# A change to a kernel

A Trainium2 kernel in Tile. Each change is traced through the code before it is run; then its result is given, and at the end why.

## The inputs

From the reference program:

~~~python
D_MODEL = 2048
BATCH = 1
SEQ = 512
DEPTH = 1
GRID_W = 64
CTX_LEN = 256
HG_HEADS = 8
HG_DK = 128
HG_DV = 128
HG_WIDTH = HG_HEADS * HG_DV
HG_CHUNK = 32
ATT_HEADS = 8
ATT_KV_HEADS = 2
HEAD_DIM = 128
ATT_WIDTH = ATT_HEADS * HEAD_DIM
WINDOW = 128
ATT_BLOCK = 128
ROPE_THETA = 10000.0
D_MIX = HG_WIDTH + ATT_WIDTH
HG_COLS = 3 * HG_HEADS * HG_DK + 2 * HG_HEADS * HG_DV
ATT_COLS = (ATT_HEADS + 2 * ATT_KV_HEADS) * HEAD_DIM
IN_COLS = HG_COLS + ATT_COLS
D_FF = ((8 * D_MODEL + 3 * 256 - 1) // (3 * 256)) * 256
N_MOD = 6
RMS_EPS = 1e-6
NEG_INF = -1e30
LB_SLACK = 1.0
kernel_name = "hymba_style_hgrn2_window_gqa_dit_block"
_drawn_inputs = setup_inputs
def setup_inputs(seed: int = 0) -> dict:
    key = jax.random.key(seed)
    ks = jax.random.split(key, 17)
    nrm = lambda k, shape, s: s * jax.random.normal(k, shape, jnp.float32)
    hg_lb = nrm(ks[9], (DEPTH + 1, 2, HG_HEADS * HG_DK), 0.1).at[DEPTH].add(LB_SLACK)
    return {
        "x": nrm(ks[0], (BATCH, SEQ, D_MODEL), 1.0),
        "c": nrm(ks[1], (BATCH, D_MODEL), 1.0),
        "ctx": nrm(ks[2], (BATCH, CTX_LEN, D_MODEL), 1.0),
        "c_ctx": nrm(ks[3], (D_MODEL,), 1.0),
        "w_mod": nrm(ks[4], (DEPTH, D_MODEL, N_MOD * D_MODEL), 0.5 * D_MODEL ** -0.5),
        "b_mod": nrm(ks[5], (DEPTH, N_MOD * D_MODEL), 0.01),
        "norm_mix_g": 1.0 + nrm(ks[6], (DEPTH, D_MODEL), 0.05),
        "norm_ffn_g": 1.0 + nrm(ks[7], (DEPTH, D_MODEL), 0.05),
        "w_in": nrm(ks[8], (DEPTH, D_MODEL, IN_COLS), D_MODEL ** -0.5),
        "hg_lb": hg_lb,
        "hg_norm_g": 1.0 + nrm(ks[10], (DEPTH, HG_DV), 0.05),
        "q_norm_g": 1.0 + nrm(ks[11], (DEPTH, HEAD_DIM), 0.05),
        "k_norm_g": 1.0 + nrm(ks[12], (DEPTH, HEAD_DIM), 0.05),
        "attn_sink": nrm(ks[13], (DEPTH, ATT_HEADS), 1.0),
        "w_out": nrm(ks[14], (DEPTH, D_MIX, D_MODEL), D_MIX ** -0.5),
        "w_gate_up": nrm(ks[15], (DEPTH, D_MODEL, 2 * D_FF), D_MODEL ** -0.5),
        "w_down": nrm(ks[16], (DEPTH, D_FF, D_MODEL), D_FF ** -0.5),
    }
def setup_inputs(seed=0):
    import zlib
    import numpy as np
    out = dict(_drawn_inputs(seed))
    spreads = {}
    factors = {'ctx': 4.188,
     'b_mod': 5.477,
     'norm_mix_g': 5.85,
     'norm_ffn_g': 3.647,
     'hg_norm_g': 6.611,
     'q_norm_g': 8.0,
     'k_norm_g': 8.0,
     'attn_sink': 8.0}
    for name, (base, spread) in spreads.items():
        noise = np.random.default_rng([zlib.crc32(name.encode()), seed]).standard_normal(out[name].shape)
        drawn = base * np.exp(spread * noise) if base else spread * noise
        out[name] = __import__('jax').numpy.asarray(drawn.astype(out[name].dtype))
    for name, factor in factors.items():
        out[name] = (out[name] * factor).astype(out[name].dtype)
    return out
~~~

## The kernel

This version passes the check below. Parts that the changes do not touch are left out, as marked.

~~~python
import math
from contextlib import ExitStack
import concourse.bass as bass
import concourse.tile as tile
from concourse import mybir
from concourse._compat import with_exitstack
from concourse.masks import make_identity
F32 = mybir.dt.float32
F32R = mybir.dt.float32r
I32 = mybir.dt.int32
U8 = mybir.dt.uint8
AF = mybir.ActivationFunctionType
# ... lines 13 to 15 left out
P = 128
D = 2048
KC = D // P
T = 512
NT = T // P
C = 256
NTC = C // P
HD = 128
D_FF = 5632
EPS = 1e-6
SCALE = HD ** -0.5
W_COLS = 512
COL_Q, COL_FF, COL_FB, COL_I, COL_G, COL_AQ, COL_KV = 0, 1024, 2048, 3072, 4096, 5120, 6144
# ... lines 29 to 35 stand in the diff
    strict = None
    def __init__(self):
        self.clk = dict.fromkeys(("pe", "dve", "act", "pool", "sp", "dma"), 0.0)
        self.wr, self.rd, self.slot, self.rings = {}, {}, {}, {}
    @staticmethod
    def span(ap):
        dims = list(ap.ap)
        lo = ap.offset
        if str(ap.space) != bass.MemoryType.DRAM:
            lo, dims = lo % max(dims[0][0], 1), dims[1:]
        return lo, lo + sum(abs(st) * (n - 1) for st, n in dims) + 1
    def last(self, table, ap, skip=None):
        lo, hi = self.span(ap)
        return max((e for a, b, e, eng in table.get(ap.tensor.name, ()) if a < hi and lo < b and eng != skip),
                   default=-1.0)
    def ready(self, aps):
        return max((self.last(self.wr, ap) for ap in aps), default=-1.0) + self.LAT
    def note(self, table, ap, end, eng):
        lo, hi = self.span(ap)
        t = table.setdefault(ap.tensor.name, [])
        t[:] = [x for x in t if not (lo <= x[0] and x[1] <= hi and (x[3] == eng or table is self.wr))]
        t.append((lo, hi, end, eng))
    def tile(self, pool, shape, dt, tag, name, bufs):
        t = pool.tile(shape, dt, tag=tag, name=name, bufs=bufs)
        self.slot[t.tensor.name] = (self.rings.setdefault((id(pool), tag), []), bufs)
        return t
    def used(self, name):
        return max([e for t in (self.wr, self.rd) for _, _, e, _ in t.get(name, ())], default=-1.0)
    def start(self, eng, outs, ins):
        s = self.clk[eng]
        for ap in ins:
            s = max(s, self.last(self.wr, ap) + self.LAT)
        for ap in outs:
            s = max(s, self.last(self.wr, ap, "pe" if eng == "pe" else None) + self.LAT,
                    self.last(self.rd, ap, eng) + self.LAT)
            name = ap.tensor.name
            if name in self.slot:
                ring, bufs = self.slot.pop(name)
                if len(ring) >= bufs:
                    old = min(ring, key=self.used)
                    ring.remove(old)
                    s = max(s, self.used(old) + self.LAT)
                    self.wr.pop(old, None), self.rd.pop(old, None)
                ring.append(name)
# ... lines 80 to 94 left out
class Timed:
    def __init__(self, engine, name, est):
        self.engine, self.name, self.est, self.table = engine, name, est, None
    def __getattr__(self, op):
        f = getattr(self.engine, op)
        def call(*a, **k):
            if op == "dma_start":
                self.est.dma(self.name, a[0], a[1])
            else:
                aps = [x for x in (*a, *k.values()) if hasattr(x, "tensor") and x is not a[0]]
                outs = [a[0]] + [k[x] for x in ("accum_out",) if k.get(x) is not None]
# ... lines 106 to 111 left out
    def cost(self, op, a, k):
        size = lambda ap: math.prod(ap.shape[1:])
        n = size(a[0])
        if self.name == "pe":
# ... lines 116 to 118 left out
            if k.get("tile_position") is not None:
                return max(0.214, n * 0.00168) * 0.4
            return max(0.107, n * 0.000422) if a[2].dtype == F32R else max(0.214, n * 0.00168)
        if self.name == "act":
# ... lines 123 to 125 left out
            if func in (AF.Sigmoid, AF.Exp, AF.Silu):
# ... lines 127 to 141 left out
def tile_block(ctx: ExitStack, tc: tile.TileContext, x, c, ctx_in, c_ctx, w_mod, b_mod, norm_mix_g,
# ... lines 143 to 145 left out
    est = Estimate()
# ... lines 147 to 150 left out
    w_mod, b_mod, w_in, w_out = w_mod[0], b_mod[0], w_in[0], w_out[0]
    w_gate_up, w_down = w_gate_up[0], w_down[0]
    psum = ctx.enter_context(tc.tile_pool(name="psum", bufs=1, space=PSUM))
    const = ctx.enter_context(tc.tile_pool(name="const", bufs=1))
    dram = ctx.enter_context(tc.tile_pool(name="dram", bufs=1, space=bass.MemoryType.DRAM))
    def mm_bank():
        return est.tile(psum, [P, 512], F32, "mm", "mm", 4)
    def aux_bank():
        return est.tile(psum, [P, 512], F32, "aux", "aux", 4)
    mix_d = dram.tile([D, T], F32, name="mix_d")
# ... lines 161 to 164 left out
    gtm_d = dram.tile([1, D], F32, name="gtm_d")
    gtf_d = dram.tile([1, D], F32, name="gtf_d")
    x1_d = dram.tile([T, D], F32, name="x1_d")
    y_d = dram.tile([T, D], F32, name="y_d")
    sf_d = dram.tile([2 * N_UP, 7, P, SC], F32R, name="sf_d")
# ... lines 170 to 179 left out
    def rsqrt(tmp, v, shape, tag, eng=None, bufs=2):
        eng = eng or pool
        y = est.tile(tmp, shape, F32, tag + "y", "rs_y", bufs)
        t = est.tile(tmp, shape, F32, tag + "t", "rs_t", bufs)
        dve.tensor_scalar(y.bitcast(I32), v.bitcast(I32), 1, None, op0=ALU.arith_shift_right)
        dve.tensor_scalar(y.bitcast(I32), y.bitcast(I32), -1.0, RSQRT_SEED, op0=ALU.mult, op1=ALU.add)
        for _ in range(3):
# ... lines 187 to 192 left out
    rows_src = [
        [("c", c.rearrange("o (j p) -> (o j) p", p=P)), ("cc", c_ctx.rearrange("(j p) -> j p", p=P))],
        [("bsh", b_mod[0:D].rearrange("(j p) -> j p", p=P)),
         ("bsc", b_mod[D:2 * D].rearrange("(j p) -> j p", p=P)),
         ("gm", norm_mix_g.rearrange("o (j p) -> (o j) p", p=P))],
        [("lb0", hg_lb[0].rearrange("e (j p) -> (e j) p", p=P)),
         ("lb1", hg_lb[1].rearrange("e (j p) -> (e j) p", p=P)),
         ("bsh2", b_mod[3 * D:4 * D].rearrange("(j p) -> j p", p=P)),
         ("bsc2", b_mod[4 * D:5 * D].rearrange("(j p) -> j p", p=P)),
# ... lines 202 to 215 left out
    def turn_cols(base, n, r):
        ps = aux_bank()
# ... lines 218 to 223 left out
    c_col = const.tile([P, 32], F32, name="c_col")
    lbc = const.tile([P, 16], F32, name="lbc")
    lb1m = const.tile([P, 16], F32, name="lb1m")
    def lower_bounds(lt):
# ... lines 228 to 232 left out
        dve.tensor_tensor(e0, a0, mx, op=ALU.subtract)
        dve.tensor_tensor(e1, a1, mx, op=ALU.subtract)
# ... lines 235 to 240 left out
    ab2 = const.tile([P, 2, KC], F32, name="ab2")
    def mm3(ps, a, b, start, stop, first=None):
        first = start if first is None else first
        pe.matmul(ps, a[0], b[0], start=first, stop=False, skip_group_check=True)
        pe.matmul(ps, a[0], b[1], start=False, stop=False, skip_group_check=True)
        pe.matmul(ps, a[1], b[0], start=False, stop=stop, skip_group_check=True)
    def split(dst_hi, dst_lo, src):
        act.activation(dst_hi, src, AF.Copy)
        dve.tensor_tensor(dst_lo, src, dst_hi.bitcast(F32), op=ALU.subtract)
    class Weights:
        def __init__(self, wp, b_raw, b_hl, look, queue):
            self.queue = queue
            self.wp, self.b_raw, self.b_hl, self.look = wp, b_raw, b_hl, look
            self.src, self.raw, self.hl, self.parts = [], [], [], []
            self.n = 0
        def add(self, w, rows, c0, N, G):
            S = 512 // N
            for i in range(0, len(rows), G):
                r0 = rows[i] * P
                for g in range(0, G, S):
                    self.parts.append((len(self.src), g, S, N))
                self.src.append((w[r0:r0 + G * P, c0:c0 + N].rearrange("(g p) n -> p g n", p=P), G, N))
        def load(self, upto):
            while len(self.raw) < min(upto, len(self.src)):
# ... lines 265 to 267 left out
                self.raw.append(raw)
        def ahead(self, upto):
            while len(self.hl) < min(upto, len(self.parts)):
                i, g, S, N = self.parts[len(self.hl)]
                self.load(i + self.b_raw)
                hi = est.tile(self.wp, [P, S, N], F32R, "wh", "wh", self.b_hl)
                lo = est.tile(self.wp, [P, S, N], F32R, "wl", "wl", self.b_hl)
                split(hi, lo, self.raw[i][:, g:g + S, :])
                self.hl.append((hi, lo))
        def get(self):
# ... lines 278 to 280 left out
            t = self.hl[i]
            self.hl[i] = None
            return t
    class Lane:
        def __init__(self, lead, slack):
            self.q, self.need, self.extra, self.lead, self.slack = [], (), 0.0, lead, slack
        def add(self, g):
            self.q.append(g)
        def step(self):
            while self.q:
                try:
                    w = next(self.q[0])
                except StopIteration:
                    self.q.pop(0)
# ... lines 295 to 297 left out
        def tick(self):
            n = 0
            while self.q and n < 4 and est.ready(self.need) + self.slack + self.extra <= clk["pe"] and \
# ... lines 301 to 303 left out
        def drain(self, until=None):
            while self.q if until is None else until in self.q:
                self.step()
    lane, lane2, mod_lane = Lane(2.5, 2.0), Lane(6.0, 1.0), Lane(4.0, 1.5)
    def tick():
        lane2.tick()
        lane.tick()
        mod_lane.tick()
    def proj_a(ws, rows, hT, toks, N, evac, before=None):
        toks = range(toks) if isinstance(toks, int) else toks
        banks = {t: mm_bank() for t in toks}
        for s in range(0, len(rows), 2):
            if before is not None:
                before(s)
            parts = [ws.get(), ws.get()]
            for t in toks:
                for g, (hi, lo) in enumerate(parts):
                    kc = rows[s + g]
                    mm3(banks[t][:, :N], [hv(hT, i, kc)[:, t * P:(t + 1) * P] for i in range(2)],
                        (hi[:, 0, :], lo[:, 0, :]), start=(s + g == 0), stop=(s + g == len(rows) - 1))
                tick()
                if s + 2 >= len(rows):
                    evac(t, banks[t])
    def proj_b(ws, hT, n_tok, N, evac, t0=0):
# ... lines 328 to 330 left out
        S = 512 // N
        banks = [mm_bank() for _ in range(nb // per)]
        n = 0
        for s in range(0, KC, G):
            parts = [ws.get(), ws.get()]
            for b in range(nb):
                ps = banks[b // per][:, (b % per) * n_tok:(b % per + 1) * n_tok]
                for g in range(G):
                    kc = s + g
                    mm3(ps, [w[:, g % S, b * P:(b + 1) * P] for w in parts[g // S]],
                        [hv(hT, i, kc)[:, t0:t0 + n_tok] for i in range(2)],
                        start=(kc == 0), stop=(kc == KC - 1), first=(kc == 0 and b % per == 0))
# ... lines 343 to 346 left out
                if s + G >= KC and (b + 1) % per == 0:
                    evac(b // per, banks[b // per])
    hT_st = ExitStack()
    hT = [[None] * 4 for _ in range(2)]
    for q in range(3, -1, -1):
        hq = hT_st.enter_context(tc.tile_pool(name=f"hT{q}", bufs=1))
# ... lines 353 to 355 left out
    cp = ctx_st.enter_context(tc.tile_pool(name="cT", bufs=1))
# ... lines 357 to 359 left out
    with tc.tile_pool(name="ring", bufs=1, side="right") as ringp, \
            tc.tile_pool(name="start", bufs=1, side="right") as sp:
        wms, xss = {}, {}
        def ring():
            return est.tile(ringp, [P, D], F32, "ring", "ring", RING)
        def load_mod(i):
            g, r0 = i // 4, i % 4 * 512
            if g < KC // 2:
                wm = ring().rearrange("p (k s n) -> p k s n", s=2, n=2 * P)
                for s in range(2):
                    c0 = s * D + 2 * g * P
                    sp_q.dma_start(wm[:, :, s, :], w_mod[r0:r0 + 512, c0:c0 + 2 * P]
                                   .rearrange("(k p) n -> p k n", p=P))
                wms[i] = wm
        def load_next():
            if order:
                order.pop(0)()
        order = [lambda i=i: load_mod(i) for i in range(4)] + [lambda t=t: load_x(t) for t in range(NT, NT + NTC)]
        order += [lambda i=i: load_mod(i) for i in range(4, 2 * KC)]
# ... lines 379 to 382 left out
        xT = sp.tile([P, KC, T + C], F32, name="xT")
        ws0 = Weights(sp, 2, 2, 2, act)
        ws0.add(w_in, list(range(KC)), COL_KV, 512, 1)
# ... lines 386 to 388 left out
        g.append(load_cols(sp, 1, act))
# ... lines 390 to 392 left out
        dve.tensor_tensor(c_col, col("c", 0, 32), c_sig, op=ALU.mult)
        turn_cols(*g[1])
        dve.tensor_scalar(col("bsc", 0, 16), col("bsc", 0, 16), 1.0, None, op0=ALU.add)
        c_pad = sp.tile([P, KC, 32], F32, name="c_pad")
        pool.memset(c_pad, 0.0)
        for v in range(2):
            dve.tensor_copy(c_pad[:, :, v], c_col[:, 16 * v:16 * v + 16])
        abs_, pmss = {}, {}
        def mod_a(g, half):
            if g >= KC // 2:
                return
            if half == 0:
                pmss[g] = aux_bank()
            pm = pmss[g]
            for i in range(4 * g + 2 * half, 4 * g + 2 * half + 2):
                for j in range(4):
                    k = 4 * (i % 4) + j
                    pe.matmul(pm[32 * j:32 * j + 32, :], c_pad[:, k, :], wms[i][:, j, :, :],
                              start=(k < 4), stop=(k >= KC - 4), tile_position=(0, 32 * j),
                              skip_group_check=True)
# ... lines 413 to 417 left out
        def mod_b(g):
            if g >= KC // 2:
                return
            pms = pmss.pop(g)
            pcol = aux_bank()
            for b in range(4):
                pe.matmul(pcol[:, 2 * b:2 * b + 2], pms[:, b * P:(b + 1) * P], sel[:, 0:2],
                          start=(b == 0), stop=(b == 3), skip_group_check=True)
# ... lines 426 to 433 left out
        def h_part(kc):
            ab = abs_.pop(kc)
            flat = rows.rearrange("p a b -> p (a b)")
            for v, (t0, n, h) in enumerate(((0, T, hT), (T, C, cT))):
# ... lines 438 to 440 left out
                dve.scalar_tensor_tensor(hv(h, 1, kc), xk, shift, hv(h, 0, kc).bitcast(F32),
                                         op0=ALU.add, op1=ALU.subtract)
        def main0(kc):
            hi, lo = ws0.get()
            for n, h, banks in ((NT, hT, lat_b), (NTC, cT, ctx_b)):
                for t in range(n):
                    mm3(banks[t], [hv(h, i, kc)[:, t * P:(t + 1) * P] for i in range(2)], (hi[:, 0, :], lo[:, 0, :]),
                        start=(kc == 0), stop=(kc == KC - 1))
        ss = sp.tile([P, NT + NTC], F32, name="ss")
        def x_turn(t):
            xs = xss.pop(t)
# ... lines 452 to 464 left out
        def x_rows(t0, n):
            dve.tensor_scalar(ss[:, t0:t0 + n], ss[:, t0:t0 + n], 1.0 / D, EPS, op0=ALU.mult, op1=ALU.add)
            rstd = rsqrt(sp, ss[:, t0:t0 + n], [P, n], f"rx{n}", dve, 1)
            dve.tensor_tensor(rows[:, t0:t0 + n], ident[:, None, :].to_broadcast([P, n, P]),
                              rstd[:, :, None].to_broadcast([P, n, P]), op=ALU.mult)
            pr = aux_bank()
# ... lines 471 to 482 left out
        lat_b = [mm_bank() for _ in range(NT)]
        ctx_b = [aux_bank() for _ in range(NTC)]
        for kc in range(KC + 1):
# ... lines 486 to 488 left out
            if kc < KC:
# ... lines 490 to 492 left out
    r_st = ctx.enter_context(ExitStack())
    wp = r_st.enter_context(tc.tile_pool(name="wp", bufs=1, side="right"))
    iop = r_st.enter_context(tc.tile_pool(name="io", bufs=1, side="right"))
    lat_st = ExitStack()
    mp = lat_st.enter_context(tc.tile_pool(name="mp", bufs=1, side="right"))
    kv_st = ExitStack()
    kvp = kv_st.enter_context(tc.tile_pool(name="kvp", bufs=1, side="right"))
    all_k = list(range(KC))
    mix_order = list(range(8, 16)) + list(range(0, 8))
    ws = Weights(wp, 3, 6, 4, sp_q)
    for half in range(2):
        ws.add(w_in, all_k, COL_I + 512 * half, 512, 2)
    for half in range(2):
        for d in range(2):
            ws.add(w_in, all_k, (COL_FF, COL_FB)[d] + 512 * half, 512, 2)
    for c0 in (COL_G, COL_AQ, COL_AQ + 512, COL_I, COL_I + 512):
        ws.add(w_in, all_k, c0, 512, 2)
    for pr in range(4):
        for c0 in (COL_Q, COL_FF, COL_FB):
            ws.add(w_in, all_k, c0 + 256 * pr, 256, 4)
    ws.add(w_in, all_k, COL_G + 512, 512, 2)
    for half in range(2):
        for j in (0, 1, 2, 3, 3) if half else range(4):
            ws.add(w_out, mix_order[8 * half:8 * half + 8], 512 * j, 512, 2)
    ws.ahead(1)
# ... lines 518 to 524 left out
    def mod_acc(mp, c0, res):
        acc = est.tile(mp, [P, 512], F32, "m_acc", "m_acc", 1)
        res.append(acc)
# ... lines 528 to 570 left out
    def mod_gate(j, c0, dst):
        t = est.tile(mp, [P, 512], F32, "m_r", "m_r", 1)
        yield from mod_row(mp, c0 + 512 * j, t)
        pool.dma_start(dst[0:1, 512 * j:512 * j + 512], t[0:1, :])
        yield
# ... lines 576 to 587 left out
    def ctx_states(half, d, f):
# ... lines 589 to 602 left out
        last = order[-1]
# ... lines 604 to 668 left out
    proj_a(ws, all_k, hT, NT, 512, g_evac(0))
    lane.drain()
    cx_st.close()
    at_st = ExitStack()
    ape = at_st.enter_context(tc.tile_pool(name="at_early", bufs=1, side="right"))
    ap = at_st.enter_context(tc.tile_pool(name="at", bufs=1, side="right"))
# ... lines 675 to 677 left out
    pool.dma_start(sink_b, attn_sink.to_broadcast([P, 8]))
    def tables(gsrc, res):
# ... lines 680 to 683 left out
        pool.dma_start(gb, gsrc.to_broadcast([P, P]))
        yield [cs, gb]
        dve.tensor_tensor(cs[:, 0], cs[:, 0], gb[:, None, :].to_broadcast([P, NT, P]), op=ALU.mult)
# ... lines 687 to 689 left out
        for b in range(2):
            for a in range(2):
                dve.tensor_tensor(sv[:, :, a, b, :], sv[:, :, a, b, :],
                                  gv[:, a, 1 - b, :][:, None, :].to_broadcast([P, NT, 32]),
                                  op=ALU.mult)
        yield
    def head_norms(srcs, nh, tag):
        n = len(srcs) * nh
        s = est.tile(ap, [P, n], F32, tag, tag, 1)
        for i, src in enumerate(srcs):
# ... lines 700 to 705 left out
        r = rsqrt(ap, s, [P, n], tag, bufs=1)
        yield [r]
        return r
    def normed(src, nh, r, res):
# ... lines 710 to 713 left out
        res.append(xr)
        yield [xr]
    def roped(src, nh, r, t, cs, res):
# ... lines 717 to 722 left out
        for b in range(2):
            dve.tensor_tensor(t1h[:, :, :, b, :], x5[:, :, :, 1 - b, :],
                              s4[:, :, b, :][:, None, :, :].to_broadcast([P, nh, 2, 32]), op=ALU.mult)
        xh = xr[:, :nh * P].rearrange("p (h d) -> p h d", d=P)
        dve.tensor_tensor(xh, xh, cs[:, 0, t, :][:, None, :].to_broadcast([P, nh, P]), op=ALU.mult)
# ... lines 728 to 733 left out
    def k_prep():
        order = list(range(NT, NT + NTC)) + list(range(NT))
# ... lines 736 to 740 left out
        for i, t in enumerate(order + [None]):
            kr = None
            if t is not None:
# ... lines 744 to 746 left out
                else:
                    yield from normed(srcs[i], 2, rk[:, 2 * i:2 * i + 2], res)
                    kh = res[0][:, :256].rearrange("p (h d) -> p h d", d=P)
                    dve.tensor_tensor(kh, kh, tab[1][:, None, :].to_broadcast([P, 2, P]), op=ALU.mult)
                    yield
                kr = res[0]
            if pend is not None:
                tp, kp = pend
                yield [kp]
                pt = aux_bank()
# ... lines 757 to 765 left out
    def q_evac(kv):
        def evac(t, bank):
            while kv and len(n_roped) < t - 1:
# ... lines 769 to 773 left out
    def q_prep(kv):
# ... lines 775 to 777 left out
        for t in list(range(NT)) + [None]:
            res = [None]
            if t is not None:
                res = []
                yield from roped(srcs[t], 4, rq[:, 4 * t:4 * t + 4], t, q_tab[0], res)
                n_roped.append(t)
            if pend is not None:
                tp, qr = pend
                yield [qr]
                pt = aux_bank()
# ... lines 788 to 797 left out
    def weighted(kv, qb, p, k0, nb):
        yield p
        po = aux_bank()
        blocks = [(384 + (b - nb) * P, k0 + b) for b in range(nb)] + [(384 + b * P, NT + b) for b in range(NTC)]
        pend = None
        for i, (o, t) in enumerate(blocks + [(None, None)]):
            pT = None
            if t is not None:
                pt = aux_bank()
# ... lines 807 to 810 left out
            yield pend[1] if pend is not None else None
            if pend is not None:
                mm3(po, [v[:, pend[0], kv * P:(kv + 1) * P] for v in v_hl], pend[1], start=(i == 1), stop=(t is None))
# ... lines 814 to 820 left out
    def attend(kv, qb):
# ... lines 822 to 825 left out
        while len(lane2.q) > 1:
# ... lines 827 to 829 left out
        for h in range(4):
            p.append(est.tile(ap, [P, 640], F32, "p", "p", 6))
            lhs = [x[:, h * P:(h + 1) * P] for x in qT]
            b0, b1 = aux_bank(), aux_bank()
# ... lines 834 to 865 left out
    proj_a(ws, all_k, hT, NT, 512, q_evac(0))
    lane.add(q_prep(0))
    proj_a(ws, all_k, hT, NT, 512, q_evac(1))
    lane.add(q_prep(1))
    for half in range(2):
        proj_a(ws, all_k, hT, NT, 512, i_evac(half))
    while lane.q:
        lane.step()
        lane2.step()
    lane2.drain()
    at_st.close()
    kv_st.close()
    hg_st = ExitStack()
    hga, hgb, hp_ = (hg_st.enter_context(tc.tile_pool(name=n, bufs=1, side="right")) for n in ("hga", "hgb", "hg"))
    sc_z = []
    for d in range(2):
        z = hp_.tile([P, NT, P], F32, name=f"sc_z{d}")
        pool.memset(z, 0.0)
        sc_z.append(z)
# ... lines 885 to 889 left out
    def f_evac_h(fs, pr, d):
        def evac(h, bank):
            if h == 0:
                if d == 1:
                    lane.drain()
                fs.append(est.tile(hgb, [P, 2, T], F32, "hf", "hf", 3))
# ... lines 896 to 902 left out
    def gates(fs, res):
        pcs, facs, steps = [], [], []
        for d in range(2):
            pc = est.tile(hp_, [P, 2, T], F32, "hP", "hP", 2)
            pcs.append(pc)
            fac = est.tile(hp_, [P, 8, 16], F32, "fac", "fac", 2)
            pool.memset(fac, 1.0)
            facs.append(fac)
            fv = fs[d].rearrange("p h (n j) -> p (h n) j", j=32)
            pv = pc.rearrange("p h (n j) -> p (h n) j", j=32)
            steps.append((fv, pv, list(range(32)) if d == 0 else list(range(31, -1, -1))))
# ... lines 914 to 923 left out
        for d in range(2):
# ... lines 925 to 928 left out
            v.append((ORD[d], dl, fac[:, :, 0:4], fac[:, :, 4:8], fac[:, :, y0:y0 + 4], fac[:, :, 14]))
# ... lines 930 to 943 left out
        res.append((pcs, facs))
        yield
    class Unit:
        pass
# ... lines 948 to 950 left out
    def decays(u):
        d, pc, k, fac, q = u.d, u.pc, u.k, u.fac, u.q
        bcf = lambda a, n: a[:, :, :, None].to_broadcast([P, 4, n, 32])
        last = 31 if d == 0 else 0
# ... lines 955 to 957 left out
        for j, kinv, _ in pairs:
            dve.reciprocal(kinv[:, j::2], c32(pc)[:, j::2])
            yield
        for j, kinv, _ in pairs:
            tt(kinv[:, j::2], c32(k)[:, j::2], kinv[:, j::2], op=ALU.mult)
        for j, kinv, kdec in pairs:
            tt(kdec[:, j::2], kinv[:, j::2], c32(pc)[:, j::2, last][:, :, None].to_broadcast([P, 8, 32]), op=ALU.mult)
# ... lines 965 to 967 left out
        for j, _, kdec in pairs:
# ... lines 969 to 981 left out
    def scores(u):
        d = u.d
        u.sb = [aux_bank(), aux_bank()]
        pt = aux_bank()
        for g in range(NT):
            pe.matmul(u.sb[g // 2][:, 192 * (g % 2):192 * (g % 2) + 192], u.kx[:, 4 * g:4 * g + 4].rearrange("p c e -> p (c e)"),
                      u.qy[:, g].rearrange("p c e -> p (c e)"), start=(g % 2 == 0), stop=True, skip_group_check=True)
        yield
        u.go = [0, 1, 2] if d == 0 else [3, 2, 1]
        for j, g in enumerate(u.go):
# ... lines 992 to 996 left out
    def states(u):
# ... lines 998 to 1000 left out
        for i in range(2):
            ps = u.sb[i][:, :384].rearrange("p (g n) -> p g n", g=2)
            gs = slice(2 * i, 2 * i + 2)
            for b in range(2):
                rb = slice(64 * b, 64 * b + 64)
                c0 = 64 * d + 64 * b if d == b else (128 if d == 0 else 0)
                dve.copy_predicated(sc_z[d][rb, gs, rb], (mask_f, mask_b)[d][rb, None, :].to_broadcast([64, 2, 64]),
# ... lines 1008 to 1010 left out
        pu = aux_bank()
        for j, g in enumerate(u.go):
            pe.matmul(pu[:, j * P:(j + 1) * P], u.kbt[:, j, :], u.v[:, g, :], start=(j == 0), stop=True,
                      skip_group_check=True)
# ... lines 1015 to 1019 left out
        for j, g in enumerate(u.go):
# ... lines 1021 to 1025 left out
    def outputs(u0, u1, sct):
        hh = u0.hh
        yield [sct, u1.sts]
        po = aux_bank()
        for g in range(NT):
            sl = slice(g * P, (g + 1) * P)
            pe.matmul(po[:, sl], sct[:, g, :], u0.v[:, g, :], start=(g == 0), stop=False,
                      skip_group_check=True)
            for u in (u0, u1):
                pe.matmul(po[:, sl], u.qbar[:, sl], u.st[g], start=False, stop=(u is u1),
                          skip_group_check=True)
# ... lines 1037 to 1040 left out
        on = io_tile("on")
# ... lines 1042 to 1055 left out
    def gate_head(hh, on):
        gt = io_tile("gt")
        pool.dma_start(g3(gt), g_d[:, hh * P:(hh + 1) * P].rearrange("(t p) n -> p t n", p=P))
        if on is None:
            on = io_tile("on2")
            pool.dma_start(g3(on), o_d[:, (hh - 4) * P:(hh - 3) * P].rearrange("(t p) n -> p t n", p=P))
        yield [gt, on]
        dve.tensor_tensor(gt, gt, on, op=ALU.mult)
        yield [gt]
        pt = aux_bank()
        for g in range(NT):
            transpose(pt[:, g * P:(g + 1) * P], gt[:, g * P:(g + 1) * P])
        act.activation(on, pt, AF.Copy, scale=col("hgn"))
        act.dma_start(mix_d[hh * P:(hh + 1) * P, :], on)
        yield
    def later(us):
        if len(us) >= 3 and us[-3] is not None:
# ... lines 1073 to 1078 left out
        if len(us) >= 2 and us[-2] is not None:
# ... lines 1080 to 1082 left out
    def recurrence(pr, q, fs):
# ... lines 1084 to 1087 left out
        for h in range(2):
# ... lines 1089 to 1091 left out
            for d in range(2):
# ... lines 1093 to 1097 left out
                us.append(u)
                yield from decays(u)
                yield from later(us)
        for _ in range(2):
            us.append(None)
            yield from later(us)
    for pr in range(4):
        q = est.tile(hgb, [P, 2, T], F32, "hq", "hq", 2)
        proj_b(ws, hT, T, 256, q_evac_h(q))
        fs = []
        for d in range(2):
            proj_b(ws, hT, T, 256, f_evac_h(fs, pr, d))
        lane.add(recurrence(pr, q, fs))
    proj_a(ws, all_k, hT, NT, 512, g_evac(1))
    for hh in range(4, 8):
        lane.add(gate_head(hh, None))
    hT_st.close()
    xg = ctx.enter_context(tc.tile_pool(name="xg", bufs=1))
    x1 = [xg.tile([P, NT, 512], F32, tag="big", name=f"x1{j}", bufs=4) for j in range(4)]
    ssj = xg.tile([P, NT, 4], F32, name="ssj")
    gts = {}
    def load_gate(gp, j):
        gts[j] = est.tile(gp, [P, 512], F32, "gt", "gt_c", 2)
        sp_q.dma_start(gts[j], gtm_d[0:1, 512 * j:512 * j + 512].to_broadcast([P, 512]))
# ... lines 1122 to 1135 left out
    def mix_pools(st, right):
        mT = [[None] * 2 for _ in range(2)]
        for q in (1, 0):
            mq = st.enter_context(tc.tile_pool(name=f"mT{right}{q}", bufs=1, **({"side": "right"} if right else {})))
            for i in range(2):
                mT[i][q] = mq.tile([P, 4, T], F32R, name=f"mT{right}{i}{q}")
        return mT
    def mixer(mT, base, raw_tile):
        raw, n = {}, [0]
        def upto(k, limit=8):
            while n[0] < min(k, 8):
                for i in range(n[0], min(n[0] + 3, limit)):
                    if i not in raw:
                        kc = mix_order[base + i]
                        raw[i] = raw_tile()
                        sp_q.dma_start(raw[i], mix_d[kc * P:(kc + 1) * P, :])
                i = n[0]
# ... lines 1153 to 1160 stand in the diff
    upto = mixer(mT, 0, lambda: est.tile(hp_, [P, T], F32, "mraw", "mraw", 2))
    for j in range(4):
        def before(s):
            if j == 0:
                upto(s + 4)
            if s == 4:
                for jj in (0, 1) if j == 0 else (j + 1,):
                    if jj < 4:
                        load_x1(jj)
                if j < 3:
                    load_gate(gp, j + 1)
        if j == 0:
            mod_lane.drain(mod_tasks[3])
            load_gate(gp, 0)
        proj_a(ws, list(range(8)), mT, NT, 512, add_gated(gp, j), before)
# ... lines 1176 to 1182 stand in the diff
    upto = mixer(mT, 8, io_tile)
    load_gate(gp, 0)
    fx = ctx.enter_context(tc.tile_pool(name="fx", bufs=1))
    ss2 = fx.tile([P, NT], F32, name="ss2")
    PRODUCTS = ((0, 0), (2, 2), (5, 5), (3, 4), (1, 6), (4, 3), (6, 1))
    class Step:
        pass
    steps = []
    for g in range(N_UP):
        for s in range(8):
            u = Step()
            u.up, u.g, u.a, u.first, u.last = True, g, s, s == 0, s == 7
            u.src = [w_gate_up[(s + 8 * h) * P:(s + 8 * h + 1) * P, :].rearrange("p (u n) -> p u n", u=2)
                     [:, :, SC * g:SC * g + SC] for h in range(2)]
            steps.append(u)
    for v, e in enumerate(ENDS):
        n0 = ENDS[v - 4] if v >= 4 else 0
        for s in range(n0, e):
            u = Step()
            u.up, u.g, u.b, u.a, u.first, u.last = False, v % 4, v // 4, 8 + s, s == n0, s == e - 1
            u.src = [w_down[(2 * s + h) * P:(2 * s + h + 1) * P, 2 * SC * (v % 4):2 * SC * (v % 4) + 2 * SC]
                     .rearrange("p (u n) -> p u n", u=2) for h in range(2)]
            steps.append(u)
    FIN = len(ENDS) // 4 - 1
    def st_load(i):
        if i < len(steps):
            u = steps[i]
            u.x = est.tile(fx, [P, 8, SC], F32, "fx", "fx", 3)
            for h in range(2):
                sp_q.dma_start(u.x[:, 2 * h:2 * h + 2, :], u.src[h])
    def st_sums(i):
        if i < len(steps):
            u = steps[i]
            xx = u.x
            dve.tensor_tensor(xx[:, 4:6, :], xx[:, 0:1, :].to_broadcast([P, 2, SC]), xx[:, 1:3, :], op=ALU.add)
            dve.tensor_tensor(xx[:, 6, :], xx[:, 4, :], xx[:, 2, :], op=ALU.add)
            dve.tensor_tensor(xx[:, 7, :], xx[:, 6, :], xx[:, 3, :], op=ALU.add)
            u.hi = est.tile(fx, [P, 7, SC], F32R, "fh", "fh", 3)
            act.activation(u.hi[:, 0:3, :], xx[:, 1:4, :], AF.Copy)
    def st_high(i):
# ... lines 1223 to 1266 stand in the diff
    def turn(s, h):
        if s >= 8:
            return
        if h == 0:
            new_set(s)
            xa[s] = est.tile(fx, [P, 8, SC], F32, "fx", "fx", 3)
        kc = s + 8 * h
        pt = aux_bank()
        for n, t in enumerate((2, 3, 0, 1)):
            pe.matmul(pt[:, n * P:(n + 1) * P], x1[kc // 4][:, t, (kc % 4) * P:(kc % 4 + 1) * P], diag[:, t, :],
                      start=True, stop=True, skip_group_check=True)
        act.activation(xa[s][:, 2 * h:2 * h + 2, :], pt.rearrange("p (h t) -> p h t", h=2), AF.Identity,
# ... lines 1279 to 1285 stand in the diff
        if s < 8:
            dve.tensor_tensor(sets[s][1], xa[s][:, 1:8, :], sets[s][0].bitcast(F32), op=ALU.subtract)
    def hf(bank):
        return bank.rearrange("p (b t) -> p b t", b=2)
    def evac_up(g, banks):
        p1, p2, p6, p7, q4, q5, p3 = banks
        e = est.tile(xg, [P, 4, 512], F32, "big", "big", 4)
        r, u0, t, u1 = (e[:, k, :] for k in range(4))
        act.activation(r, p1, AF.Copy)
        yield
        dve.tensor_tensor(u0, p2, r, op=ALU.add)
# ... lines 1297 to 1320 stand in the diff
        return d[:, 2 * SC * j:2 * SC * j + 2 * SC].rearrange("(a p) n -> p a n", p=P)
# ... lines 1322 to 1341 stand in the diff
        c = est.tile(xg, [P, 4, 512], F32, "big", "big", 4)
        c11, r, c21, t = (quad(c, h, n) for h, n in ((0, 1), (0, 0), (1, 1), (1, 0)))
        gt, z = prepared[j] if b == FIN else (None, None)
        def done(h, n):
            if z is not None:
                ck = quad(c, h, n)
                dve.tensor_tensor(ck, ck, gt[:, None, SC * n:SC * n + SC].to_broadcast([P, 2, SC]), op=ALU.mult)
                dve.tensor_tensor(ck, ck, quad(z, h, n), op=ALU.add)
                sp_q.dma_start(quad(rows_of(out, j), h, n), ck)
        act.activation(r, p1, AF.Copy)
        yield
# ... lines 1353 to 1368 stand in the diff
                if b == 0:
                    pool.dma_start(y, c[:, a, :])
                else:
                    pool.dma_start(y, c[:, a, :], accum_op=ALU.add)
                yield
            return
        pool.dma_start(c, rows_of(y_d, j), accum_op=ALU.add)
# ... lines 1376 to 1381 stand in the diff
        pool.dma_start(rows_of(out, j), c)
        yield
    def run_step(i, hooks):
        u = steps[i]
        ah, al = sets[u.a]
        if u.first:
            n = sum(v.last for v in steps[:i])
            u.banks = [(mm_bank if (n + k) % 2 == 0 else aux_bank)() for k in range(7)]
        else:
            u.banks = steps[i - 1].banks
        for k, (fa, fb) in enumerate(PRODUCTS):
            if k in hooks:
                hooks[k]()
            for b in range(2):
                w = [v[:, fb, b * P:(b + 1) * P] if u.up else v[:, fb, :] for v in (u.hi, u.lo)]
                a = [v[:, fa, :] if u.up else v[:, fa, b * P:(b + 1) * P] for v in (ah, al)]
                mm3(u.banks[k][:, b * SC:(b + 1) * SC], *((w, a) if u.up else (a, w)), start=u.first, stop=u.last,
                    first=u.first and b == 0)
    uses = {}
    for i, u in enumerate(steps):
        uses.setdefault(u.a, []).append(i)
# ... lines 1403 to 1405 left out
        due[q] = t = min(uses[q[0]][0] - 3, t - 1)
    def reload(i):
        for _ in range(2):
            if not parts or due[parts[0]] > i or uses[parts[0][0] - 8][-1] > i:
                return
            n, k, (f0, f1) = parts.pop(0)
            if n not in sets:
                new_set(n)
            pool.dma_start(sets[n][k].bitcast(F32)[:, f0:f1, :],
                           sf_d[2 * (n - 8) + k].bitcast(F32)[f0:f1].rearrange("f p n -> p f n"))
# ... lines 1416 to 1426 stand in the diff
        if i >= 8:
            st_load(i + 4)
        st_sums(i + 2)
        run_step(i, {0: lambda: turn(i + 2, 0), 3: lambda: turn(i + 2, 1)} if i < 8 else {})
        g = None
        if u.last:
            g = evac_up(u.g, u.banks) if u.up else evac_down(u.g, u.b, u.banks)
            next(g)
        st_high(i + 2)
        if i < 8:
# ... lines 1437 to 1458 stand in the diff
    import numpy as np
    half = HD // 2
    nf = half // 2
    inv = (np.float32(10000.0) ** (-np.arange(nf, dtype=np.float32) / np.float32(nf))).astype(np.float32)
    t = np.arange(T)
    rope = np.zeros((2, T, HD), np.float32)
    for a, pos in enumerate((t // 64, t % 64)):
        ang = (pos.astype(np.float32)[:, None] * inv).astype(np.float32)
        for b in range(2):
            s = slice(a * half + b * nf, a * half + (b + 1) * nf)
# ... lines 1469 to 1477 left out
def kernel(**inputs):
# ... lines 1479 to 1485 left out
    for name, a in given.items():
        arrays[f"in_{name}_dram"] = a
        args.append(nc.dram_tensor(f"in_{name}_dram", a.shape, mybir.dt.from_np(a.dtype),
                                   kind="ExternalInput").ap())
    args.append(nc.dram_tensor("out_0_dram", (1, T, D), F32, kind="ExternalOutput").ap())
# ... lines 1491 to 1494 left out
~~~

## The check

Each version is built for the chip and then run in the instruction-level simulator with its race detector on. The run must end, and the outputs must be finite and agree with the reference within bounds. A version can fail by a data race, a semaphore race, a deadlock, NaN or inf, wrong values, a read of memory that it has not written, or a refusal by the build. The simulator fills memory that was never written with NaN and refuses most reads of bytes that still belong to an earlier tile. Tile gives a tile its slot at its first write; tiles of one tag take their slots in the order in which the code first writes them, while other ready work may be reordered; a deadlock over slots is found when the kernel is built.

## Change 1, to the kernel above

~~~diff
--- before.py
+++ after.py
@@ -29,7 +29,7 @@
 RING = 5
 SC = 256
 N_UP = D_FF // SC
-ENDS = (2, 3, 5, 6, 8, 9, 11, 12, 14, 15, 17, 18, 22, 22, 22, 22)
+ENDS = (2, 3, 5, 6, 8, 9, 11, 12, 14, 15, 16, 17, 22, 22, 22, 22)
 RSQRT_SEED = float(0x5F3759DF)
 class Estimate:
     LAT = 0.13
@@ -1153,8 +1153,6 @@
                 split(hv(mT, 0, i), hv(mT, 1, i), raw[i])
                 n[0] += 1
         return upto
-    for j in range(4):
-        mod_lane.add(mod_gate(j, 5 * D, gtf_d))
     m_st = ExitStack()
     gp = m_st.enter_context(tc.tile_pool(name="gp", bufs=1))
     mT = mix_pools(m_st, 0)
@@ -1176,7 +1174,9 @@
     m_st.close()
     lane.drain()
     lane2.drain()
+    mod_lane.drain()
     hg_st.close()
+    lat_st.close()
     m_st = ExitStack()
     mT = mix_pools(m_st, 1)
     gp = m_st.enter_context(tc.tile_pool(name="gq", bufs=1, side="right"))
@@ -1223,44 +1223,85 @@
         if i < len(steps):
             u = steps[i]
             act.activation(u.hi[:, 3:7, :], u.x[:, 4:8, :], AF.Copy)
-    def st_low(i):
+    def st_low(i, parted=False):
         if i < len(steps):
             u = steps[i]
             u.lo = est.tile(fx, [P, 7, SC], F32R, "fl", "fl", 3)
-            dve.tensor_tensor(u.lo, u.x[:, 1:8, :], u.hi.bitcast(F32), op=ALU.subtract)
+            for a, b in ((0, 3), (3, 7)) if parted else ((0, 7),):
+                dve.tensor_tensor(u.lo[:, a:b, :], u.x[:, 1 + a:1 + b, :], u.hi.bitcast(F32)[:, a:b, :],
+                                  op=ALU.subtract)
     def a_sums(xx):
         dve.tensor_tensor(xx[:, 4:6, :], xx[:, 0:1, :].to_broadcast([P, 2, SC]), xx[:, 1:3, :], op=ALU.subtract)
+        yield
         dve.tensor_tensor(xx[:, 6, :], xx[:, 5, :], xx[:, 1, :], op=ALU.subtract)
         dve.tensor_tensor(xx[:, 7, :], xx[:, 6, :], xx[:, 3, :], op=ALU.add)
+    gw = m_st.enter_context(tc.tile_pool(name="gw", bufs=1, side="right"))
+    c_pad = gw.tile([P, KC, 32], F32, name="c_pad2")
+    pool.memset(c_pad, 0.0)
+    dve.tensor_copy(c_pad[:, :, 0], c_col[:, 0:KC])
+    g_row = gw.tile([P, 512], F32, name="g_row")
+    pool.memset(g_row, 0.0)
+    for j in range(4):
+        pool.dma_start(g_row[32 * j:32 * j + 1, :], b_mod[5 * D + 512 * j:5 * D + 512 * j + 512][None, :])
+    gws, pg = {}, []
+    def gate_load(k):
+        if k < KC:
+            gws[k] = est.tile(gw, [P, D], F32, "gw", "gw", 3)
+            pool.dma_start(gws[k], w_mod[k * P:(k + 1) * P, 5 * D:6 * D])
+    def gate_rows(k):
+        if k == 0:
+            pg.append(aux_bank())
+        w = gws.pop(k)
+        for j in range(4):
+            pe.matmul(pg[0][32 * j:32 * j + 32, :], c_pad[:, k, :], w[:, 512 * j:512 * j + 512], start=(k == 0),
+                      stop=(k == KC - 1), tile_position=(0, 32 * j), skip_group_check=True)
+        gate_load(k + 3)
+    for k in range(3):
+        gate_load(k)
     for j in range(3):
         def before(s):
             if j == 0:
                 upto(s + 4)
+            if j == 2:
+                gate_rows(s // 2)
             if s == 4:
                 load_gate(gp, j + 1)
         proj_a(ws, list(range(8)), mT, NT, 512, add_gated(gp, j, True), before)
-    mod_lane.drain()
     est.strict = tc
     for i in range(3):
         st_load(i)
     last = add_gated(gp, 3, True)
-    proj_a(ws, list(range(8)), mT, (0, 1), 512, last)
-    for i in range(2):
-        st_sums(i)
-        st_high(i)
-    for i in range(2):
-        st_low(i)
-    proj_a(ws, list(range(8)), mT, (2, 3), 512, last)
-    m_st.close()
-    lat_st.close()
-    r_st.close()
-    asets = ctx.enter_context(tc.tile_pool(name="asets", bufs=1, side="right"))
+    def before(s):
+        gate_rows(4 + s // 2)
+        if s == 2:
+            st_sums(0)
+            st_high(0)
+        if s == 4:
+            st_low(0)
+        if s == 6:
+            st_sums(1)
+            st_high(1)
+    proj_a(ws, list(range(8)), mT, (0, 1), 512, last, before)
+    def before(s):
+        if s > 0:
+            gate_rows(7 + s // 2)
+        if s == 0:
+            st_low(1)
+    proj_a(ws, list(range(8)), mT, (2, 3), 512, last, before)
+    for k in range(11, KC):
+        gate_rows(k)
     dve.tensor_reduce(ss2, ssj, axis=AX.X, op=ALU.add)
     dve.tensor_scalar(ss2, ss2, 1.0 / D, EPS, op0=ALU.mult, op1=ALU.add)
     rstd = rsqrt(fx, ss2, [P, NT], "r2", dve, 1)
     diag = est.tile(fx, [P, NT, P], F32, "gtr", "diag", 1)
     dve.tensor_tensor(diag, ident[:, None, :].to_broadcast([P, NT, P]), rstd[:, :, None].to_broadcast([P, NT, P]),
                       op=ALU.mult)
+    dve.tensor_tensor(g_row, pg[0], g_row, op=ALU.add)
+    for j in range(4):
+        pool.dma_start(gtf_d[0:1, 512 * j:512 * j + 512], g_row[32 * j:32 * j + 1, :])
+    m_st.close()
+    r_st.close()
+    asets = ctx.enter_context(tc.tile_pool(name="asets", bufs=1, side="right"))
     sets, xa = {}, {}
     def new_set(n):
         sets[n] = [est.tile(asets, [P, 7, SC], F32R, f"a{i}", f"a{i}", 8) for i in range(2)]
@@ -1279,7 +1320,8 @@
                        bias=ab2[:, 1, kc:kc + 1], scale=ab2[:, 0, kc:kc + 1])
     def form_sums(s):
         if s < 8:
-            a_sums(xa[s])
+            for _ in a_sums(xa[s]):
+                pass
             act.activation(sets[s][0][:, 0:3, :], xa[s][:, 1:4, :], AF.Copy)
             act.activation(sets[s][0][:, 3:7, :], xa[s][:, 4:8, :], AF.Copy)
     def form_low(s):
@@ -1297,24 +1339,28 @@
         dve.tensor_tensor(r, p6, r, op=ALU.add)
         yield
         dve.tensor_tensor(t, r, p7, op=ALU.subtract)
+        yield
         dve.tensor_tensor(u1, t, q4, op=ALU.add)
+        dve.tensor_tensor(t, q5, t, op=ALU.subtract)
         dve.tensor_tensor(r, q5, r, op=ALU.subtract)
-        dve.tensor_tensor(t, q5, t, op=ALU.subtract)
+        act.activation(t, t, AF.Silu)
+        yield
+        xx = est.tile(xg, [P, 8, SC], F32, "big", "big", 4)
         dve.tensor_tensor(r, p3, r, op=ALU.add)
-        yield
-        act.activation(t, t, AF.Silu)
         act.activation(r, r, AF.Silu)
-        yield
-        xx = est.tile(xg, [P, 8, SC], F32, "big", "big", 4)
         dve.tensor_tensor(xx[:, 0:4:2, :], hf(t), hf(u1), op=ALU.mult)
+        yield
         dve.tensor_tensor(xx[:, 1:4:2, :], hf(r), hf(u0), op=ALU.mult)
-        yield
-        a_sums(xx)
+        sums = a_sums(xx)
+        next(sums)
+        yield
+        next(sums, None)
         hl = [est.tile(xg, [P, 7, SC], F32R, "big", "big", 4) for _ in range(2)]
         act.activation(hl[0], xx[:, 1:8, :], AF.Copy)
         yield
-        dve.tensor_tensor(hl[1], xx[:, 1:8, :], hl[0].bitcast(F32), op=ALU.subtract)
-        for i in range(2):
+        for i, (a, b) in enumerate(((0, 3), (3, 7))):
+            dve.tensor_tensor(hl[1][:, a:b, :], xx[:, 1 + a:1 + b, :], hl[0].bitcast(F32)[:, a:b, :],
+                              op=ALU.subtract)
             pool.dma_start(sf_d[2 * g + i].bitcast(F32).rearrange("f p n -> p f n"), hl[i].bitcast(F32))
             yield
     def rows_of(d, j):
@@ -1322,20 +1368,15 @@
     def quad(c, h, n):
         return c[:, 2 * h:2 * h + 2, SC * n:SC * n + SC]
     def prepare(j):
+        gt = est.tile(fx, [P, 512], F32, "gtr", "gtr", 1)
+        pool.dma_start(gt, gtf_d[0:1, 512 * j:512 * j + 512].to_broadcast([P, 512]))
         z = None
         if j == 3:
-            z = est.tile(xg, [P, 4, 512], F32, "big", "big", 4)
-            pool.dma_start(z, rows_of(y_d, j))
-        if j > 0:
-            yield
-        gt = est.tile(fx, [P, 512], F32, "gtr", "gtr", 1)
-        pool.dma_start(gt, gtf_d[0:1, 512 * j:512 * j + 512].to_broadcast([P, 512]))
-        prepared[j] = gt, z
-        yield
-        if j == 3:
+            z = zs[0]
             dve.tensor_tensor(z, z, gt[:, None, :].to_broadcast([P, 4, 512]), op=ALU.mult)
             pool.dma_start(z, rows_of(x1_d, j), accum_op=ALU.add)
-            yield
+        prepared[j] = gt, z
+    zs = []
     prepared = {}
     def evac_down(j, b, banks):
         p1, p2, p6, p7, q4, q5, p3 = (hf(x) for x in banks)
@@ -1353,16 +1394,21 @@
         dve.tensor_tensor(c11, p2, r, op=ALU.add)
         dve.tensor_tensor(r, p6, r, op=ALU.add)
         yield
+        dve.tensor_tensor(t, r, p7, op=ALU.subtract)
         done(0, 1)
-        dve.tensor_tensor(t, r, p7, op=ALU.subtract)
+        yield
         dve.tensor_tensor(c21, t, q4, op=ALU.add)
+        done(1, 1)
+        dve.tensor_tensor(t, q5, t, op=ALU.subtract)
         dve.tensor_tensor(r, q5, r, op=ALU.subtract)
-        dve.tensor_tensor(t, q5, t, op=ALU.subtract)
+        done(1, 0)
+        yield
         dve.tensor_tensor(r, p3, r, op=ALU.add)
-        for h, n in ((0, 0), (1, 1), (1, 0)):
-            done(h, n)
-        if z is not None:
-            return
+        done(0, 0)
+        if z is None:
+            moves.append(move(j, b, c, gt))
+        yield
+    def move(j, b, c, gt):
         if b < FIN:
             for a in range(4):
                 y = rows_of(y_d, j)[:, a, :]
@@ -1376,6 +1422,7 @@
         yield
         yield
         dve.tensor_tensor(c, c, gt[:, None, :].to_broadcast([P, 4, 512]), op=ALU.mult)
+        prepare(j + 1)
         pool.dma_start(c, rows_of(x1_d, j), accum_op=ALU.add)
         yield
         yield
@@ -1416,11 +1463,14 @@
     for s in range(2):
         turn(s, 0)
         turn(s, 1)
-    form_sums(0)
-    form_low(0)
-    form_sums(1)
-    form_low(1)
-    tail = []
+    for s in range(2):
+        form_sums(s)
+        form_low(s)
+    tail, moves = [], []
+    def advance(gens):
+        for x in list(gens):
+            if next(x, gens) is gens:
+                gens.remove(x)
     for i, u in enumerate(steps):
         if i <= 8:
             st_load(i + 3)
@@ -1437,22 +1487,26 @@
             form_sums(i + 2)
         if g:
             next(g)
-        for x in list(tail):
-            if next(x, tail) is tail:
-                tail.remove(x)
-        st_low(i + 2)
+        advance(tail)
+        if not u.up and u.b == 0 and u.g < 2:
+            advance(tail)
+        st_low(i + 2, not tail and not g)
         if i < 8:
             form_low(i + 2)
         if g:
-            next(g, None)
+            next(g)
             tail.append(g)
+        advance(moves)
         if not u.up and u.b == FIN and u.first:
-            tail.append(prepare(u.g))
+            if u.g == 0:
+                prepare(0)
+            if u.g == 3:
+                zs.append(est.tile(xg, [P, 4, 512], F32, "big", "big", 4))
+                pool.dma_start(zs[0], rows_of(y_d, 3))
         reload(i)
-    while tail:
-        for x in list(tail):
-            if next(x, tail) is tail:
-                tail.remove(x)
+    while tail or moves:
+        advance(tail)
+        advance(moves)
 _INS = ["x", "c", "ctx", "c_ctx", "w_mod", "b_mod", "norm_mix_g", "norm_ffn_g", "w_in", "hg_lb",
         "hg_norm_g", "q_norm_g", "k_norm_g", "attn_sink", "w_out", "w_gate_up", "w_down"]
 def _constants():
~~~

### Trace

1. Hunks in order.
 - `ENDS`: entries 10 and 11 go from 17, 18 to 16, 17 (ranges of down steps).
 - The `mod_gate(j, 5 * D, gtf_d)` tasks go.
 - `mod_lane.drain()` and `lat_st.close()` move up, next to `hg_st.close()`.
 - `st_low` can split in two; `a_sums` becomes a generator.
 - New pool `gw` on the right: `c_pad2`, `g_row`, tag `gw` with 3 slots, one aux bank `pg`, writes to `gtf_d`.
 - The tail of the mixer interleaves `gate_rows` with `st_*`; `diag` moves before `m_st.close()`.
 - `form_sums` runs `a_sums` to its end.
 - `evac_up`, `evac_down`, `prepare` are re-timed; `move` and `moves` are new; tags `big` (4) and `gtr` (1).
 - The step loop gets `advance`, and `zs` is made at the last column.

2. `ENDS`. Columns: g=2 covers 0-4, 5-10, 11-15, 16-21; g=3 covers 0-5, 6-11, 12-16, 17-21. Each of 22 blocks occurs once, and the total stays 88 down steps. Does each set still get its place among 8? Set s replaces s-8. s=16 is first used in v11, s=8 last in v8. s=20 replaces 12, last used at v11's first step; it is needed at v12's seventh, ten steps later. s=21 replaces 13, last used at v11's second step; it is needed at v12's eighth, also ten later. `reload` places up to two parts a step. The list `parts` is built in left-out lines; compared with the old table the margin shrinks by one step out of eleven.

3. Pool stack. On the right: wp, io, mp, then hga/hgb/hg. `hg_st.close()` then `lat_st.close()` is last-in-first-out. Who could still use `mp`? Only the mod generators, and `mod_lane.drain()` stands before it. The new `m_st` opens mT, gq, gw on the right and closes before `r_st`; `fx` is on the left.

4. Space. In the mixer tail: xg 32832, fx 67584 + 2048 (small tiles apart), wp 3×4096 + 12×2048 = 36864, if the left-out raw tile is `[P, G, N]`, mT 32768, gw 24576 + 2048 + 2048 = 28672: 200768 bytes plus io, gq, const. The passing code's last phase holds asets 16×7168 = 114688, xg 32832, fx 69632: 217152 plus const. That exceeds 208 KiB, so the builder's limit is above it. About 16 KB is left for io and gq, whose sizes are partly left out; gq shows two 2 KiB gates. No refusal can be derived.

5. `gate_rows` counting. j=2 calls s=0,2,4,6: k=0..3. The next `before` gives 4..7, the one after it (s>0) 8, 9, 10, then `range(11, KC)`: 11..15. All 16 once. Each calls `gate_load(k + 3)`, after 0, 1, 2 are preloaded, so `gws.pop(k)` always finds its tile. Slot of k+3 is freed by the matmuls of k, already issued.

6. `gate_rows` operands. Output `[32, 512]` at partition 32j, stationary `c_pad[:, k, :]` `[128, 32]`, moving `[128, 512]` fp32, one bank, the same form as `mod_a`. Does start at k=0 for j=1 wipe j=0? The Trainium skill's PSUM page says clearing covers the bank only on the quadrants written; each j has its own. The row tile is one, so the row-tile collision does not arise. All 128 rows of `pg` are written before `dve.tensor_tensor(g_row, pg[0], g_row, ...)`; `g_row` is memset first, then row 32j gets `b_mod`. Values: `c_col[:, 0:KC]` is silu(c) by 128-blocks, matching rows k*P of `w_mod`. Rebinding `c_pad` affects `mod_a`'s closure, but that ran before. `gtf_d` is written before any `prepare`.

7. Split sums in the mixer tail. `st_sums(0)`, `st_high(0)`, `st_low(0)`, `st_sums(1)`, `st_high(1)`, then `st_low(1)` in the next call: each reads what the previous wrote, and x0, x1 are free for `xa[0]`, `xa[1]`. `ssj` is complete before `tensor_reduce`.

8. `evac_up`. Yields: Y1 (r), Y2, Y3 (t), Y4 (u1, t, r, silu t), Y5, Y6, Y7, Y8, Y9. At the last step i three `next` reach Y3; i+1 gives Y4, ..., i+6 gives Y9, i+7 ends, before i+8. The formulas hold: t = r-p7 precedes r = q5-r; `xx` rows 0, 2 and 1, 3 exist before `next(sums)`; `hl[1]` is whole before its DMA at i=1.

9. Suspicion: q4 and q5 are now read after `run_step(i+1)` in the code, while that step's bank k=5 needs q4's slot. Is this a cycle? Group n+1 takes from p3's tag three slots (p1, p6, q4), and from the other the free one, p2, p7, q5. So PE waits for DVE's `u1`, `t` and `r`. Ahead of those on DVE are `st_low(i+2)` and `st_sums(i+3)`, on ACT `hi(i+3)`, whose slot comes from step i's matmuls, already complete. Neither needs PE's step i+1. Matmul waits, DVE proceeds, even if each engine keeps code order; no cycle. p3 (Y5) is not needed by group n+1.

10. Up to down. Last up step 175: Y3. Step 176 advances twice: Y4, Y5. 177: down evac v0 writes c0 first, then Y6, Y7. 178: Y8, Y9. `big` order: e, xx, c0, hl0, hl1. hl1 needs e, last read at Y6. c1 at 180 takes a slot freed by then. n=23's first aux bank at 178 takes p3 of group 21, read at Y5 in 176. Banks q4, q5, p3 of v0 are read at 178 after run_step; the only slot that DVE waits for before them in that step is e's. It goes through.

11. `evac_down`. It has five yields, so three bare `next` are safe. `done(0,1)`, `done(1,1)`, `done(1,0)`, `done(0,0)` each follow the quad's last arithmetic, and c11, c21 are not read again.

12. Final columns; L is v12's last step. `moves.append` falls in segment five: L+2. Moves: L+2 DMA, L+3, L+4 multiply then `prepare(1)`; v13 ends at L+7. v13's move multiplies at L+11, `prepare(2)`; v14 ends at L+13. v14's at L+17, `prepare(3)`; v15 (five steps) ends L+18. `prepared[j]` exists every time, the last by one step. `zs` is made at L+14, before L+17. Tag `gtr`: each `gt` is created after its predecessor's last multiply. `big`: c12, c13, c14, z, then c15 at L+18 needs c12, whose DMA out is issued at L+6. The read of `y_d` into z follows v11's four accumulating DMAs in code, and Tile orders them. For v15 `move(3)` is not created, so `prepare(4)` is not called. The closing `while tail or moves` finishes both.

13. Weighing: no fault followed to its end. The riskiest new access is `prepared[3]` at L+18, closed by `prepare(j + 1)` in `move` at L+17; next, the late q4/q5 reads, closed in step 9. What stays open is the room for `gw` beside io and gq, and the unprinted `parts`. The forecast is a pass.

Verdict before the run: it passes the check (chance of passing: 82 in 100).

### Result

The version passed the check. It also gave the right result on a Trainium2 chip.

## Why change 1 passed

A near version deadlocked:

~~~text
DeadlockException: Deadlock detected!
Tile fx_22166 (needed by I-22167, InstDMACopy from kernel.py::107) is waiting for a slot of tag 'fx' (without tag= or offset=, a tile's tag is its name) of pool 'fx' (bufs=3); all of that tag's slots are held by fx_21974, fx_22043, fx_22104.
Tile big_22097 (needed by I-22159, InstTensorTensor from kernel.py::107) is waiting for a slot of tag 'big' (without tag= or offset=, a tile's tag is its name) of pool 'xg' (bufs=4); all of that tag's slots are held by big_21960, big_21965, big_22096, big_22154.
[cut]
~~~

From that version to this one:

~~~diff
--- before.py
+++ after.py
@@ -30,5 +30,5 @@
 SC = 256
 N_UP = D_FF // SC
-ENDS = (2, 3, 5, 6, 8, 9, 11, 12, 14, 15, 17, 18, 22, 22, 22, 22)
+ENDS = (2, 3, 5, 6, 8, 9, 11, 12, 14, 15, 16, 17, 22, 22, 22, 22)
 RSQRT_SEED = float(0x5F3759DF)
 class Estimate:
@@ -1369,18 +1369,13 @@
         return c[:, 2 * h:2 * h + 2, SC * n:SC * n + SC]
     def prepare(j):
+        gt = est.tile(fx, [P, 512], F32, "gtr", "gtr", 1)
+        pool.dma_start(gt, gtf_d[0:1, 512 * j:512 * j + 512].to_broadcast([P, 512]))
         z = None
         if j == 3:
-            z = est.tile(xg, [P, 4, 512], F32, "big", "big", 4)
-            pool.dma_start(z, rows_of(y_d, j))
-        if j > 0:
-            yield
-        gt = est.tile(fx, [P, 512], F32, "gtr", "gtr", 1)
-        pool.dma_start(gt, gtf_d[0:1, 512 * j:512 * j + 512].to_broadcast([P, 512]))
-        prepared[j] = gt, z
-        yield
-        if j == 3:
+            z = zs[0]
             dve.tensor_tensor(z, z, gt[:, None, :].to_broadcast([P, 4, 512]), op=ALU.mult)
             pool.dma_start(z, rows_of(x1_d, j), accum_op=ALU.add)
-            yield
+        prepared[j] = gt, z
+    zs = []
     prepared = {}
     def evac_down(j, b, banks):
@@ -1428,4 +1423,5 @@
         yield
         dve.tensor_tensor(c, c, gt[:, None, :].to_broadcast([P, 4, 512]), op=ALU.mult)
+        prepare(j + 1)
         pool.dma_start(c, rows_of(x1_d, j), accum_op=ALU.add)
         yield
@@ -1493,4 +1489,6 @@
             next(g)
         advance(tail)
+        if not u.up and u.b == 0 and u.g < 2:
+            advance(tail)
         st_low(i + 2, not tail and not g)
         if i < 8:
@@ -1501,5 +1499,9 @@
         advance(moves)
         if not u.up and u.b == FIN and u.first:
-            moves.append(prepare(u.g))
+            if u.g == 0:
+                prepare(0)
+            if u.g == 3:
+                zs.append(est.tile(xg, [P, 4, 512], F32, "big", "big", 4))
+                pool.dma_start(zs[0], rows_of(y_d, 3))
         reload(i)
     while tail or moves:
~~~

The easiest place to break was tag `big`, four slots, at the change from up to down steps. Ids in the message fit this reading of the near version, which advanced the tail once per step. Step 177 makes c0 (big_21960) and `xx` (big_21965). Step 179 makes both `hl` tiles (big_22096, big_22097). Step 180 then writes c1 (big_22154) before hl1. c1 likely took the slot of `e`, so hl1's subtract, I-22159, found c0, `xx`, hl0 and c1 holding all four. `xx` and hl0 are freed only after that subtract; c0 needs the remaining DMAs of its move, written later in the code. fx_22166 waits too: `st_low`, which frees an fx slot, stands behind the subtract in the code. How the scheduler closes the loop is cut from the message.

The second `advance(tail)` under `u.b == 0 and u.g < 2` prevents this. Both `hl` tiles exist at 177, hl1 takes `e`'s slot at 178, and c1 comes only at 180, after hl0, hl1 and `xx` have their last uses issued. The rule, from the code and message: a first write must not need a slot that only later code frees, if that code depends on the write or is queued behind it.

A second tight place is `prepare(j + 1)`: with 16 and 17 in `ENDS`, `prepare(3)` runs at L+17, one step before `prepared[3]` is read. With the old table the read would come first (not run).

The trace in hindsight. The forecast was right. Step 10 decided it: recounting gives Y4 and Y5 at 176, Y6 and Y7 at 177, Y8 and Y9 at 178, c1 at 180, as it says. It did not say that a single advance would put c1 before hl1, and step 13 ranked `prepared[3]` first; that access is real and its L+17 against L+18 recounts.

Step 2 is false in "it is needed at v12's seventh, ten steps later", and again for s=21: v11 has five steps, so both distances are eleven. Its "one step out of eleven" is one out of twelve.

The result settles the room left open in step 4, which rested on left-out sizes, and the unprinted `parts` of step 2.

To carry over. When work of one generator is spread over later steps and shares a slot tag with the next phase's tiles, list first writes in code order across the phase change, and check that each slot needed is freed by code written earlier, or by later code that neither depends on that write nor is queued behind it.
